# A change to a kernel

A Trainium2 kernel in raw Bass. Each change is traced through the code before it is run; then its result is given, and at the end why.

## The inputs

From the reference program:

~~~python
D_MODEL = 1024
BATCH = 1
SEQ = 512
DEPTH = 4
CHUNK = 64
QBLOCK = 128
ROPE_THETA = 10000.0
EPS = 1e-6
N_MIXERS = 3
N_A = (DEPTH + 2) // 3
N_B = (DEPTH + 1) // 3
N_C = DEPTH // 3
A_WIDTH = D_MODEL
CONV_WIDTH = 3
B_HEADS = 16
B_HEAD_DIM = 64
B_WIDTH = B_HEADS * B_HEAD_DIM
IDX_HEADS = 8
IDX_DIM = 64
IDX_ROPE_DIM = 32
TOPK_MAX = 256
B_IN_COLS = 4 * B_WIDTH + IDX_HEADS * IDX_DIM + IDX_DIM + IDX_HEADS
C_HEADS = 16
C_Q_LORA = 384
C_KV_LORA = 256
C_NOPE = 64
C_ROPE = 32
C_V = 64
C_QK = C_NOPE + C_ROPE
C_WIDTH = C_HEADS * C_V
C_IN_COLS = C_Q_LORA + C_KV_LORA + C_ROPE + C_WIDTH
DEPTH_2 = 1
CTX_LEN = 256
GRID_W = 64
NA_HEADS = 8
HEAD_DIM = 64
NA_WIDTH = NA_HEADS * HEAD_DIM
NA_WIN_ROWS = 8
NA_WIN_COLS = 16
GM_GROUPS = 8
GM_CHUNK = 128
GM_WIDTH = D_MODEL // 2
GM_GROUP_DIM = GM_WIDTH // GM_GROUPS
PEER_HEADS = 8
PEER_N_KEYS = 128
PEER_EXPERTS = PEER_N_KEYS * PEER_N_KEYS
PEER_TOPK = 16
PEER_QDIM = 256
PEER_HALF = PEER_QDIM // 2
PEER_BLOCK = 128
def setup_inputs(seed=0):
    out = dict(first_inputs(seed))
    for name, value in second_inputs(seed + 1).items():
        if name != "x":
            out[name + "_2"] = value
    return out
def setup_inputs(seed=0):
    import zlib
    import numpy as np
    out = dict(_drawn_inputs(seed))
    spreads = {}
    factors = {'a_conv_b': 2.838,
     'b_norm': 4.298,
     'b_q_norm': 8.0,
     'b_k_norm': 8.0,
     'c_norm': 8.0,
     'c_q_lat_norm': 8.0,
     'c_kv_lat_norm': 8.0,
     'c_q_norm': 8.0,
     'c_k_norm': 8.0,
     'ctx_2': 8.0,
     'c_ctx_2': 5.755,
     'ada_b_2': 4.896,
     'norm1_g_2': 28.963,
     'norm2_g_2': 200.0,
     'na_rpb_2': 200.0,
     'gm_ln_g_2': 200.0,
     'gm_bs_2': 64.0,
     'w_proj_a_2': 3.868,
     'final_g_2': 180.287,
     'peer_u_2': 2.773}
    for name, (base, spread) in spreads.items():
        noise = np.random.default_rng([zlib.crc32(name.encode()), seed]).standard_normal(out[name].shape)
        drawn = base * np.exp(spread * noise) if base else spread * noise
        out[name] = __import__('jax').numpy.asarray(drawn.astype(out[name].dtype))
    for name, factor in factors.items():
        out[name] = (out[name] * factor).astype(out[name].dtype)
    return out
~~~

## The kernel

This version passes the check below. Parts that the changes do not touch are left out, as marked.

~~~python
import concourse.bass as bass
from concourse import mybir
from contextlib import ExitStack
P = 128
D = 1024
S = 512
KT = D // P
NT = S // P
SLOT = 4096
NEG = -1.0e30
TAKEN = -3.0e38
EPS = 1e-6
# ... lines 13 to 16 left out
C_HEADS, C_NOPE, C_ROPE = 16, 64, 32
C_QK = C_NOPE + C_ROPE
# ... lines 19 to 41 left out
CHUNK = {}
# ... lines 43 to 69 left out
def half(name, m):
# ... lines 71 to 92 left out
ROWS = {"b_qk": (0, 128), "c_qk": (128, 192), "gm_ln": (320, 512)}
N_ROWS = 832
def build(nc, wstream, cols_d, const_d, rows_d, pos_d, x_d, ctx_d, rpb_d, ws_d, out_d):
# ... lines 96 to 102 left out
    AX = mybir.AxisListType.X
    ds = bass.ds
    with ExitStack() as ctx:
# ... lines 106 to 116 left out
        rows = sb("rows", [P, N_ROWS])
        posi = sb("posi", [P, NT], i32)
        posf = sb("posf", [P, NT])
        trig = sb("trig", [P, 4, NT, 32])
        rs = sb("rs", [P, 2, S])
        ada = sb("ada", [P, 2, 48])
        small = sb("small", [P, 512])
        WORK = 32900
        def rounded(name, at, *shape):
            with ExitStack() as under:
                if at:
                    under.enter_context(nc.sbuf_tensor("under_" + name, [P, at], f32))
# ... lines 129 to 139 left out
        work = sb("work", [P, WORK])
        bank = ctx.enter_context(nc.psum_tensor("bank", [P, 8, 512], f32))
        def area(at, *shape):
            n = 1
            for k in shape:
                n *= k
            assert at + n <= WORK, (at, n)
            flat = work[:, at:at + n]
            if len(shape) == 1:
                return flat
            names = "abcd"[:len(shape)]
            return flat.rearrange("p (" + " ".join(names) + ") -> p " + " ".join(names),
                                  **{k: v for k, v in zip(names, shape)})
# ... lines 153 to 165 left out
        def signal(name):
            if name not in sems:
                sems[name] = sem(name)
            return sems[name]
# ... lines 170 to 198 left out
        def uq_dst(m, t):
            return C_QKT[:, t, 4 * m:4 * m + 4, :]
        def uk_dst(m, t):
            return C_QKT[:, t, 16 + 8 * m:24 + 8 * m, 0:C_NOPE]
        def uv_dst(m, t):
            return C_VT[:, t, m * 512:(m + 1) * 512]
        NORMS = ["a0", "b", "c", "a1", "d1", "d2", "final"]
# ... lines 206 to 208 left out
        B_QK = area(0, NT, 2048)
# ... lines 210 to 213 left out
        B_FREE = 20768
        C_LAT = area(0, NT, LAT)
        C_Z = area(5248, KT, S)
        C_QKT = area(9344, NT, 2 * C_HEADS, C_QK)
        C_VT = area(28800, NT, 1024)
        C_FREE = 21632
        work_y = area(0, KT, S)
        squares = area(16384, KT, S)
        conv_c = area(4096, 2, 512)
# ... lines 223 to 234 stand in the diff
                self.rounded = {"b": b_out_rounded, "c": c_out_rounded}[tag]
                self.q, self.k, self.v, self.z, self.bias, self.scale, self.tag = q, k, v, z, bias, scale, tag
                self.steps = 16 * NT
                self.units = 16 // group
                self.unit_steps = NT * group
                self.score_banks = (0, 1, 6)[:ahead]
                self.qF = area(at, 2, S)
                self.kF = area(at + 1024, 2, S)
                self.pT = area(at + 2048, 2, S)
                self.p = area(p_at, NT, S)
                st = small[:, 0:48].rearrange("p (u s t) -> p u s t", u=2, s=6)
# ... lines 246 to 251 stand in the diff
                    return x[0:self.dim, h % 2, :]
                return x[64 * (h % 2):64 * (h % 2) + 64, h // 2 % 2, :]
            def unit_at(self, n):
                w = (n + 6) // self.unit_steps
                return w if (n + 6) % self.unit_steps == 0 and w < self.units else None
        b_att = Attention(B_FREE, 16384, 64, 2, 3,
                          lambda t, w: B_QK[:, t, w * P:(w + 1) * P],
                          lambda t, w: B_QK[:, t, 1024 + w * P:1024 + (w + 1) * P],
# ... lines 260 to 264 left out
        c_att = Attention(C_FREE, 0, 96, 1, 2,
                          lambda t, w: C_QKT[:, t, w, :], lambda t, w: C_QKT[:, t, 16 + w, :],
                          lambda t, h: C_VT[:, t, h * 64:(h + 1) * 64],
                          C_Z, lambda qt, n: C_MASK[:, S - n:S], C_QK ** -0.5, "c")
# ... lines 269 to 290 left out
        na_st = small[:, 0:48].rearrange("p (u s t) -> p u s t", u=2, s=6)
        silu_c = small[:, 480:496]
        A1 = small[:, 256:272].rearrange("p (s k) -> p s k", s=2)
        A2 = small[:, 272:280]
        lat_st = small[:, 0:8].rearrange("p (a t) -> p a t", a=2)
        ln_st = small[:, 0:32].rearrange("p (s t) -> p s t", s=8)
# ... lines 297 to 327 left out
        def _(sp):
            for dst, src in [(xF[:, :, :], x_d), (cols[:, :], cols_d), (const[:, :], const_d),
                             (rows[:, :], rows_d), (posi[:, :], pos_d)]:
# ... lines 331 to 350 left out
            for s in range(2 * U_SLOTS):
# ... lines 352 to 355 left out
                else:
                    at = peer + 16 * (v // 8) + 8
                    sp.dma_start(ring[:, p, :].rearrange("p (k n) -> p k n", k=KT),
                                 wstream[at:at + KT].rearrange("k p n -> p k n")[:, :, v % 8 * 512:v % 8 * 512 + 512])\
# ... lines 360 to 373 left out
        def _(pe):
# ... lines 375 to 396 left out
            def norm(tag):
# ... lines 398 to 400 left out
                sq, done, turn = signal("norm_squared"), signal("norm_summed"), NORMS.index(tag)
# ... lines 402 to 404 left out
                else:
                    for k in range(KT):
                        pe.wait_ge(sq, KT * turn + k + 1)
# ... lines 408 to 443 left out
            def project_features(name, c0, n0, hi, lo, opening=None, free=(), between=None):
                made, used = signal("parts_made"), signal("parts_used")
                for m in range(2):
                    if m < len(free):
                        pe.wait_ge(signal(free[m][0]), free[m][1])
                    for j in range(4):
# ... lines 450 to 452 left out
                        fresh = opening is not None and m == 0 and j == 0
# ... lines 454 to 467 left out
            def token_chunk(c, p, ks, k_last, width, hi, lo, ready, opening=None):
                w = chunk_parts(c, len(ks), width)
                pe.wait_ge(signal("parts_made"), c + 1)
                for k in ks:
                    if opening is not None:
# ... lines 473 to 477 left out
                if opening is not None:
# ... lines 479 to 500 left out
            def index_scores():
# ... lines 502 to 514 left out
                for qt in range(1, NT):
                    for h in range(IDX_HEADS):
                        if n >= 4:
                            pe.wait_ge(relued, n - 3)
                        pe.matmul(bank[:, 2 + n % 4, 0:(qt + 1) * P], idx_q[0:64, h, qt * P:(qt + 1) * P],
                                  idx_k[0:64, 0:(qt + 1) * P], start=True, stop=True).then_inc(scored, 1)
                        n += 1
                pe.wait_ge(relued, n)
            def attention(a, modulated=()):
# ... lines 524 to 527 left out
                width = a.dim * a.group
# ... lines 529 to 535 left out
                def scores(n):
                    qt, size = n % NT, (n % NT + 1) * P
# ... lines 538 to 541 left out
                    pe.matmul(bank[:, a.score_banks[n % a.ahead], 0:size], a.operand(a.qF, n)[:, qt * P:(qt + 1) * P],
                              a.operand(a.kF, n)[:, 0:size], start=True, stop=True).then_inc(scored, 1)
# ... lines 544 to 560 left out
                for n in range(-6, a.steps):
                    if n >= 0 and n + a.ahead < a.steps:
                        scores(n + a.ahead)
                    if a.unit_at(n) is not None:
# ... lines 565 to 635 left out
            def norm_context():
                sq, done = signal("ctx_squared"), signal("ctx_summed")
                pe.wait_ge(signal("conv_convolved"), 16)
                for k in range(KT):
                    pe.wait_ge(sq, k + 1)
# ... lines 641 to 674 left out
            def neighbourhood():
                shifted, scored = signal("n_shifted"), signal("n_scored")
                scaled, turned, moved = signal("n_scaled"), signal("n_p_turned"), signal("n_p_moved")
                summed, taken = signal("n_summed"), signal("n_o_taken")
                def scores(n):
                    h, qt = n // NT, n % NT
                    half = slice(64 * (h % 2), 64 * (h % 2) + 64)
                    q = D_QF[half, h // 2, qt * P:(qt + 1) * P]
                    near = D_KF[half, h // 2, 0:S].rearrange("p (r c) -> p r c", r=8)
                    if n >= 3:
                        pe.wait_ge(shifted, n - 2)
                    pe.matmul(bank[:, n % 3, 0:256].rearrange("p (r c) -> p r c", r=8), q,
                              near[:, :, KEY_COL[qt]:KEY_COL[qt] + 32], start=True, stop=True)
                    pe.matmul(bank[:, n % 3, 256:512], q, D_KF[half, h // 2, S:S + CTX],
# ... lines 689 to 697 left out
                def values(n):
# ... lines 699 to 704 left out
                    half = slice(64 * (h % 2), 64 * (h % 2) + 64)
                    tiles = (2 * qt, 2 * qt + 1, 8, 9)
                    for j, kt in enumerate(tiles):
                        mm = pe.matmul(bank[half, 6 + h // 2 % 2, qt * P:(qt + 1) * P], D_V[:, kt, h * 64:h * 64 + 64],
# ... lines 709 to 869 left out
            attention(b_att)
# ... lines 871 to 874 left out
            attention(c_att, ADA_BESIDE)
# ... lines 876 to 892 left out
        def _(act):
            meet = Meeting(act)
            order = Order(act, "act")
            act.wait_ge(loaded, 80)
            def tables():
# ... lines 898 to 904 stand in the diff
                    if tag in FUSED:
                        act.wait_ge(signal("residual_added"), KT * (NORMS.index(tag) - 1) + k + 1)
                    if tag == "final":
                        act.wait_ge(signal("v_added"), k + 1)
                    act.activation((squares if tag in FUSED else hF)[:, k, :], xF[:, k, :], ACT.Square).then_inc(sq, 1)
                act.wait_ge(done, NORMS.index(tag) + 1)
                act.activation(rs[:, 0, :], bank[:, 0, :], ACT.Sqrt, scale=1.0 / D, bias=eps).then_inc(root, 1)
                if tag in ("a0", "b", "c", "a1"):
                    round_input(tag)
                if tag == "a0":
                    tables()
                if tag in ("d1", "d2"):
                    c, before = (0, 0) if tag == "d1" else (24, KT)
                    for k in range(KT):
                        act.wait_ge(signal("norm_scaled"), before + k + 1)
# ... lines 920 to 931 left out
            def conv_in(name):
                ready, done = signal("parts_used"), signal("conv_convolved")
                gate_c, gate_z = signal("conv_gate_c"), signal("conv_gate_z")
                before, c0 = 8 * (name == "a_in1"), CHUNK[name]
                def round_y(m):
                    act.wait_ge(done, before + m + 1)
                    act.activation(rest[:, m, :], work_y[:, m, :], ACT.Copy).then_inc(signal("rounded"), 1)
                def body(i):
                    for p in range(2):
                        m = 2 * i + p
                        act.wait_ge(ready, c0 + 4 * m + 1)
                        if not first(i):
                            act.wait_ge(done, before + m - 1)
# ... lines 945 to 953 left out
            def take_tokens(name, dst, widths, flip=0):
                ready, by_act = signal(name + "_ready"), signal(name + "_by_act")
                for m, width in enumerate(widths):
                    for t in (0, 1):
                        act.wait_ge(ready, 3 * m + t + 1)
                        act.activation(*shaped(dst(m, t), bank[:, 4 * ((half(name, m) + flip) % 2) + t, 0:width]),
                                       ACT.Copy).then_inc(by_act, 1)
            def take_alone(name, dst, widths, per, flip=0):
                ready, by_act = signal(name + "_ready"), signal(name + "_by_act")
                for m, width in enumerate(widths):
                    for t in range(NT):
# ... lines 965 to 968 left out
                        act.activation(*shaped(dst(m, t), bank[:, 4 * ((half(name, m) + flip) % 2) + t, 0:width]),
# ... lines 970 to 974 left out
            def take_b(i, dst, column):
                ready, by_act = signal("b_in_ready"), signal("b_in_by_act")
                for p in range(2):
                    for t in range(NT):
                        if t < 3:
                            act.wait_ge(ready, 6 * (i - 1) + 3 * p + t + 1)
                        else:
# ... lines 982 to 993 stand in the diff
                turned, taken = signal("idx_turned"), signal("idx_turn_taken")
                scored, relued, added = signal("idx_scored"), signal("idx_relued"), signal("idx_added")
                for h in range(IDX_HEADS + 1):
                    act.wait_ge(turned, h + 1)
                    act.activation(idx_q[0:64, h, :] if h < IDX_HEADS else idx_k[0:64, :], bank[0:64, h % 2, :],
# ... lines 999 to 1006 left out
            def attention(a):
                turned, moved = signal(a.tag + "_qk_turned"), signal(a.tag + "_qk_moved")
                weighed, p_turned, p_moved = (signal(a.tag + x) for x in ("_weighed", "_p_turned", "_p_moved"))
                shifted, summed = signal(a.tag + "_shifted"), signal(a.tag + "_pv_summed")
                width = a.dim * a.group
                def move_qk(w):
                    for i, (b, x) in enumerate(((2, a.qF), (3, a.kF))):
                        act.wait_ge(turned, 2 * w + i + 1)
                        act.activation(x[0:width, w % 2, :], bank[0:width, b, :], ACT.Copy).then_inc(moved, 1)
# ... lines 1016 to 1022 stand in the diff
                    size = (n % NT + 1) * P
                    act.wait_ge(p_turned, n + 1)
                    if n >= 2:
                        act.wait_ge(summed, n - 1)
                    act.activation(a.pT[:, n % 2, 0:size], bank[:, 4 + n % 2, 0:size], ACT.Copy).then_inc(p_moved, 1)
# ... lines 1028 to 1030 left out
                for n in range(-6, a.steps):
# ... lines 1032 to 1035 left out
                    if a.unit_at(n) is not None:
# ... lines 1037 to 1043 left out
            def latents():
                squared = signal("lat_sq")
                act.wait_ge(signal("c_lat_by_act"), 4)
                act.wait_ge(signal("c_lat_by_dve"), 4)
                for t in range(NT):
                    act.activation(area(C_FREE, C_Q_LORA), C_LAT[:, t, 0:C_Q_LORA], ACT.Square,
                                   accum_out=lat_st[:, 0, t:t + 1])
                    ins = act.activation(area(C_FREE + 512, C_KV_LORA), C_LAT[:, t, 416:672], ACT.Square,
                                         accum_out=lat_st[:, 1, t:t + 1])
                    order(ins)
                act.activation(lat_st[:, 0, :], lat_st[:, 0, :], ACT.Sqrt, scale=1.0 / C_Q_LORA, bias=eps)
                act.activation(lat_st[:, 1, :], lat_st[:, 1, :], ACT.Sqrt, scale=1.0 / C_KV_LORA, bias=eps)\
                    .then_inc(squared, 1)
            def round_latents():
                for k in range(5):
                    act.wait_ge(signal("lat_turned"), k + 1)
                    gain = col("q_lat", k) if k < 3 else col("kv_lat", k - 3)
                    act.activation(lat_rounded[:, k, :], bank[:, (4 + k) % 8, :], ACT.Copy, scale=gain)\
                        .then_inc(signal("rounded"), 1)
            def norm_context():
                sq, done, root = signal("ctx_squared"), signal("ctx_summed"), signal("ctx_root")
                act.wait_ge(signal("ctx_and_ws_in"), 32)
                for k in range(KT):
                    act.activation(D_HC[:, k, :], D_CTX[:, k, :], ACT.Square).then_inc(sq, 1)
                act.wait_ge(done, 1)
                act.activation(rs[:, 0, 0:CTX], bank[:, 4, 0:CTX], ACT.Sqrt, scale=1.0 / D, bias=eps).then_inc(root, 1)
            def spread():
                act.wait_ge(signal("vn_centred"), 1)
                for t in range(NT):
                    ins = act.activation(D_P[:, 0, 0:S], D_GV[:, t, :], ACT.Square, accum_out=ln_st[:, 1, t:t + 1])
                    order(ins)
                act.activation(ln_st[:, 2, 0:4], ln_st[:, 1, 0:4], ACT.Sqrt, scale=1.0 / 512, bias=eps)\
# ... lines 1076 to 1106 left out
            def neighbourhood():
                weighed, turned, moved = signal("n_weighed"), signal("n_p_turned"), signal("n_p_moved")
                shifted, summed = signal("n_shifted"), signal("n_summed")
                def exps(n):
                    st = na_st[:, n // NT % 2]
                    qt = n % NT
                    act.wait_ge(shifted, n + 1)
                    act.activation(D_P[:, n % 3, :], D_P[:, n % 3, :], ACT.Exp, scale=0.125,
# ... lines 1115 to 1146 left out
            def hidden_units():
# ... lines 1148 to 1189 left out
                act.activation(R_BV, R_BV, ACT.Exp).then_inc(signal("r_exp"), 1)
# ... lines 1191 to 1219 left out
            norm("b")
            take_tokens("b_idx", lambda m, t: B_IDX[:, t, m * 512:m * 512 + [512, 72][m]], [512, 72])
            take_gate("b_in", "b_in", B_Z, [(j, j) for j in range(8)])
            index_scores()
# ... lines 1224 to 1233 stand in the diff
            norm("c")
            take_tokens("c_lat", lat_dst, [416, 256])
            latents()
            take_gate("c_z", "c_z0", C_Z, [(0, 0), (1, 1)])
            round_latents()
            take_gate("c_z", "c_z0", C_Z, [(2, 2), (3, 3)])
            take_tokens("c_uk", uk_dst, [512] * 2, 1)
# ... lines 1241 to 1251 stand in the diff
            act.dma_start(D_CTX, ctx_d).then_inc(signal("ctx_and_ws_in"), 16)
            act.dma_start(D_WS, ws_d).then_inc(signal("ctx_and_ws_in"), 16)
            norm("a1")
            conv_in("a_in1")
# ... lines 1256 to 1268 left out
        def _(dve):
# ... lines 1270 to 1273 left out
            def tables():
# ... lines 1275 to 1277 left out
                for n, at, c0 in ((32, "inv32", 0), (16, "inv16", 2)):
                    ang, turns, tmp = (area(2048 * j + 1024 * (n == 16), NT, n) for j in range(3))
                    for t in range(NT):
                        order(v.tensor_scalar(ang[:, t, :], cst(at), posf[:, t:t + 1], None, ALU.mult))
# ... lines 1282 to 1284 left out
                    for part in two_pi:
                        order(v.tensor_scalar(tmp, turns, part, None, ALU.mult))
                        order(v.tensor_tensor(ang, ang, tmp, ALU.subtract))
                    order(v.tensor_scalar(ang, ang, 3.1415925, -3.1415925, ALU.min, ALU.max))
                    v.tensor_copy(trig[:, c0 + 1, :, 0:n], ang).then_inc(signal("angles"), 1)
                    order(v.tensor_scalar(tmp, ang, -1.0, None, ALU.mult))
                    order(v.tensor_tensor(tmp, tmp, ang, ALU.max))
                    v.tensor_scalar(trig[:, c0, :, 0:n], tmp, -1.0, 1.5707963267948966, ALU.mult, ALU.add)\
# ... lines 1293 to 1296 left out
            def norm(tag, gain, ready=None):
# ... lines 1298 to 1306 left out
                for k in range(KT + late):
                    if k < KT:
                        ins = v.scalar_tensor_tensor(out=hF[:, k, :], in0=xF[:, k, :], scalar=gain(k),
# ... lines 1310 to 1359 left out
            def add_residual(name, tag):
                for m in range(2):
                    p = half(name, m)
# ... lines 1363 to 1370 left out
            def take_tokens(name, dst, widths, ends, flip=0):
                ready, by_dve = signal(name + "_ready"), signal(name + "_by_dve")
                for m, width in enumerate(widths):
                    for t in (2, 3):
                        if t == 2:
                            dve.wait_ge(ready, 3 * m + 3)
                        else:
                            dve.wait_ge(signal("parts_used"), CHUNK[name] + ends[m])
                        v.tensor_copy(*shaped(dst(m, t), bank[:, 4 * ((half(name, m) + flip) % 2) + t, 0:width]))\
                            .then_inc(by_dve, 1)
# ... lines 1381 to 1412 stand in the diff
                    qt, h = 1 + n // IDX_HEADS, n % IDX_HEADS
                    w = (qt + 1) * P
                    dve.wait_ge(relued, n + 1)
                    wi = B_IDX[:, qt, 576 + h:577 + h]
# ... lines 1417 to 1428 left out
            def selection():
                top = small[:, 0:24].rearrange("p (q k) -> p q k", q=3)
# ... lines 1431 to 1442 left out
            def attention(a, modulated=()):
                scored, biased, shifted = (signal(a.tag + x) for x in ("_scored", "_biased", "_shifted"))
                p_turned, summed, o_taken = (signal(a.tag + x) for x in ("_p_turned", "_pv_summed", "_o_taken"))
                weighed, scaled = signal(a.tag + "_weighed"), signal(a.tag + "_scaled")
                def bias(n):
                    u, qt, size = n // NT % 2, n % NT, (n % NT + 1) * P
                    dve.wait_ge(scored, n + 1)
                    if n >= 4:
                        dve.wait_ge(p_turned, n - 3)
                    v.tensor_tensor_reduce(out=a.p[:, qt, 0:size], in0=bank[:, a.score_banks[n % a.ahead], 0:size],
# ... lines 1453 to 1460 stand in the diff
                    order(v.reciprocal(a.rcp[:, u, qt:qt + 1], a.sum[:, u, qt:qt + 1]))
                    v.tensor_scalar(a.p[:, qt, 0:size], a.p[:, qt, 0:size], a.rcp[:, u, qt:qt + 1], None,
                                    ALU.mult).then_inc(scaled, 1)
                def finish(h):
                    half = a.rows_of(h)
                    dve.wait_ge(summed, NT * h + NT)
                    v.tensor_tensor(hF[half, h // 2, :], bank[half, 7, :], a.z[half, h // 2, :], ALU.mult)\
# ... lines 1468 to 1470 left out
                for first_steps in range(a.ahead):
                    bias(first_steps)
                    if first_steps:
                        scale(first_steps - 1)
                for n in range(a.steps):
# ... lines 1476 to 1484 left out
                    if n + a.ahead - 1 < a.steps:
                        scale(n + a.ahead - 1)
# ... lines 1487 to 1490 left out
            def latents():
# ... lines 1492 to 1498 left out
                for t in range(NT):
                    ins = v.tensor_copy(C_QKT[:, t, 16:32, C_NOPE:C_QK],
                                        C_LAT[:, t, C_Q_LORA:C_Q_LORA + C_ROPE].rearrange("p (a d) -> p a d", a=1)
                                        .broadcast_to([P, 16, C_ROPE]))
                ins.then_inc(signal("kr_spread"), 1)
                for k in range(5):
                    gain = col("q_lat", k) if k < 3 else col("kv_lat", k - 3)
                    dve.wait_ge(signal("rounded"), ROUND["lat"] + k + 1)
                    v.scalar_tensor_tensor(out=lat_rest[:, k, :], in0=bank[:, (4 + k) % 8, :], scalar=gain,
# ... lines 1508 to 1513 left out
            def take_modulation(m, b):
                b0 = COLS["ada_b"][0]
                dve.wait_ge(signal("ada_turned"), m + 1)
                v.tensor_tensor(ada[:, :, ds(4 * m, 4)], bank[:, b, 0:8].rearrange("p (j s) -> p s j", s=2),
                                cols[:, ds(b0 + 4 * m, 4)].rearrange("p (a j) -> p a j", a=1)
                                .broadcast_to([P, 2, 4]), ALU.add).then_inc(signal("ada_taken"), 1)
# ... lines 1520 to 1532 left out
            def spatial():
                dve.wait_ge(signal("d_q_taken"), GV_TAKEN)
                for t in range(NT):
                    ins = v.reduce_sum(ln_st[:, 0, t:t + 1], D_GV[:, t, :], AX)
# ... lines 1537 to 1543 left out
                ln = rows[:, ROWS["gm_ln"][0]:ROWS["gm_ln"][0] + 512]
# ... lines 1545 to 1554 left out
            def neighbourhood():
                scored, shifted, weighed = signal("n_scored"), signal("n_shifted"), signal("n_weighed")
                turned, summed, taken = signal("n_p_turned"), signal("n_summed"), signal("n_o_taken")
                bias_made, scaled = signal("n_bias"), signal("n_scaled")
                def scale(n):
# ... lines 1560 to 1564 left out
                def finish(h):
                    half = slice(64 * (h % 2), 64 * (h % 2) + 64)
                    dve.wait_ge(summed, NT * h + NT)
                    v.tensor_copy(hF[half, h // 2, :].rearrange("p (r t c) -> p t r c", r=8, t=NT),
                                  bank[half, 6 + h // 2 % 2, :].rearrange("p (t r c) -> p t r c", t=NT, r=8))\
                        .then_inc(taken, 1)
                def bias(n):
# ... lines 1572 to 1578 left out
                    order(v.tensor_tensor_reduce(out=D_P[:, n % 3, :], in0=bank[:, n % 3, :],
                                                 in1=D_BIAS[:, h % 2, BIAS_OF[qt], :], scale=1.0,
                                                 scalar=-3.0e38, op0=ALU.add, op1=ALU.max,
                                                 accum_out=st[:, 0, qt:qt + 1]))
                    v.tensor_scalar(st[:, 2, qt:qt + 1], st[:, 0, qt:qt + 1], -0.125, None,
                                    ALU.mult).then_inc(shifted, 1)
# ... lines 1585 to 1590 left out
                for n in range(last):
                    scale(n)
# ... lines 1593 to 1626 left out
            def top16(values, out, places):
                for half in range(2):
                    sl = slice(8 * half, 8 * half + 8)
                    for x, o, i in zip(values, out, places):
                        ins = v.max(o[:, sl], x)
                    order(ins)
                    for x, o, i in zip(values, out, places):
                        ins = v.max_index(i[:, sl], o[:, sl], x)
                    order(ins)
                    if half == 0:
                        for x, o, i in zip(values, out, places):
                            ins = v.match_replace(x, o[:, sl], x, TAKEN)
                        order(ins)
            def routing():
# ... lines 1641 to 1643 left out
                iota16 = cst("iota")[:, 0:16].rearrange("p (a j) -> p a j", a=1).broadcast_to([P, P, 16])
                for t in range(NT):
# ... lines 1646 to 1652 left out
                    ins = v.tensor_tensor(R_CAND[:, :, 0:16], sv[:, :, 0, 0:1].broadcast_to([P, 8, 16]),
                                          sv[:, :, 1, :], ALU.add)
                    for h in range(PEER_HEADS):
                        ins = v.tensor_tensor(
                            R_CAND[:, h, 16:136].rearrange("p (i j) -> p i j", i=15),
                            sv[:, h, 0, 1:16].rearrange("p (i a) -> p i a", a=1).broadcast_to([P, 15, 8]),
                            sv[:, h, 1, 0:8].rearrange("p (a j) -> p a j", a=1).broadcast_to([P, 15, 8]), ALU.add)
# ... lines 1660 to 1669 left out
                    ins = v.tensor_tensor(R_BV[:, t], R_BV[:, t], R_SUM[:, 0:8].rearrange("p (h a) -> p h a", a=1)
                                          .broadcast_to([P, 8, 16]), ALU.subtract)
# ... lines 1672 to 1674 left out
                    for s in range(2):
                        order(v.tensor_tensor(R_EQ, R_RF[:, s, :].rearrange("p (k a) -> p k a", a=1)
                                              .broadcast_to([P, P, 16]), iota16, ALU.is_equal))
                        for h in range(PEER_HEADS):
                            ins = v.tensor_tensor(R_EQ2[:, h * 16:(h + 1) * 16, :], R_EQ[:, h * 16:(h + 1) * 16, :],
                                                  sif[:, h, s, :].rearrange("p (a j) -> p a j", a=1)
                                                  .broadcast_to([P, 16, 16]), ALU.mult)
                        order(ins)
                        order(v.reduce_sum(R_E[:, t, s, :], R_EQ2, AX))
                dve.wait_ge(signal("r_exp"), 1)
                for t in range(NT):
                    order(v.reduce_sum(R_SUM[:, 0:8], R_BV[:, t], AX))
                    order(v.reciprocal(R_SUM[:, 8:16], R_SUM[:, 0:8]))
                    ins = v.tensor_tensor(R_E[:, t, 2, :].rearrange("p (h k) -> p h k", h=8), R_BV[:, t],
                                          R_SUM[:, 8:16].rearrange("p (h a) -> p h a", a=1)
                                          .broadcast_to([P, 8, 16]), ALU.mult)
# ... lines 1691 to 1693 left out
            def gate_marks():
                first_hot, second_hot, gated = signal("g_a_made"), signal("g_b_made"), signal("g_summed")
                def body(m):
                    for b in range(2):
# ... lines 1698 to 1705 left out
                        v.tensor_tensor(G_B[:, b], cst("iota").rearrange("p (a r) -> p a r", a=1)
                                        .broadcast_to([P, GC, N_KEYS]), e.broadcast_to([P, GC, N_KEYS]),
# ... lines 1708 to 1712 left out
            def outputs():
# ... lines 1714 to 1730 left out
                    body(i)
                for k in range(KT):
                    dve.wait_ge(signal("v_summed"), k + 1)
                    v.scalar_tensor_tensor(out=xF[:, k, :], in0=bank[:, k, :], scalar=ada[:, 0, 40 + k:41 + k],
# ... lines 1735 to 1740 stand in the diff
            take_tokens("b_idx", lambda m, t: B_IDX[:, t, m * 512:m * 512 + [512, 72][m]], [512, 72], [4, 6])
            dve.wait_ge(signal("b_idx_by_act"), 4)
# ... lines 1743 to 1749 stand in the diff
            index_scores()
# ... lines 1751 to 1771 stand in the diff
            attention(c_att, ADA_BESIDE)
            modulated_gains()
            add_residual("c_out", "a1")
            norm("a1", lambda k: col("a_norm1", k))
# ... lines 1776 to 1790 left out
        def _(pool):
# ... lines 1792 to 1802 left out
            def neighbourhood_operands():
                bias_made, shifted = signal("n_bias"), signal("n_shifted")
# ... lines 1805 to 1822 left out
                for qt in range(NT):
                    for r in range(8):
                        part = 32 * (r % 4)
                        pool.dma_start(D_V[part:part + 32, 2 * qt + r // 4, :],
                                       rows_[r, KEY_COL[qt]:KEY_COL[qt] + 32, :]).then_inc(operands, 16)
                for h in range(NA_HEADS):
# ... lines 1829 to 1831 left out
                    for v in range(3):
                        b = D_BIAS[:, h % 2, v, 0:256].rearrange("p (k c) -> p k c", c=32)
                        ins = g.tensor_tensor(b, b, D_MASK[:, v, :].rearrange("p (a c) -> p a c", a=1)
                                              .broadcast_to([P, 8, 32]), ALU.add)
# ... lines 1836 to 1838 left out
                    if h + 1 < NA_HEADS:
                        if h >= 1:
                            pool.wait_ge(shifted, NT * h)
# ... lines 1842 to 1900 left out
def _slots(w, chunk=512):
# ... lines 1902 to 1904 left out
    for c in range(0, n, chunk):
        part = w[:, c:c + chunk]
        part = part.reshape(k // P, P, part.shape[1]).transpose(1, 0, 2).reshape(P, -1)
        out.append(np.pad(part, ((0, 0), (0, SLOT - part.shape[1]))))
    return out
def _layout(inputs):
# ... lines 1911 to 1964 left out
    at = np.arange(P)
# ... lines 1966 to 1970 left out
    const = {"ident": np.eye(P), "ones": np.ones((P, P)),
             "diag": np.where((at[:, None] < 64) & (at[None] >= 64), NEG, 0.0),
             "inv32": np.tile(inv[0], (P, 1)), "inv16": np.tile(inv[1], (P, 1)),
             "iota": np.tile(at, (P, 1)), "colmask": np.concatenate([colmask, colmask]), "eps": np.full((P, 1), EPS)}
    const = np.concatenate([const[k] for k in CONST], 1).astype(np.float32)
    rows = np.concatenate([g["b_q_norm"][0], g["b_k_norm"][0], g["c_q_norm"][0], g["c_k_norm"][0],
                           g["gm_ln_g_2"][0]])
    rows = np.tile(rows, (P, 1))
    flat = np.pad(g["na_rpb_2"][0].reshape(NA_HEADS, -1), ((0, 0), (128, 128)))
    j = np.arange(16)
    where = 128 + (j[None, :, None] - (at // 64)[:, None, None]) * 31 + c[None, None, :] - (at % 64)[:, None, None] + 15
    rpb = flat[:, where].reshape(NA_HEADS, P, 1024)
    return {"wstream": np.stack(slots), "cols": cols, "const": const, "rows": rows,
# ... lines 1984 to 2002 left out
~~~

## The check

Each version is built for the chip and then run in the instruction-level simulator with its race detector on. The run must end, and the outputs must be finite and agree with the reference within bounds. A version can fail by a data race, a semaphore race, a deadlock, NaN or inf, wrong values, a read of memory that it has not written, or a refusal by the build. The simulator fills memory that was never written with NaN and refuses most reads of bytes that still belong to an earlier tile.

## Change 1, to the kernel above

~~~diff
--- before.py
+++ after.py
@@ -223,12 +223,20 @@
         conv_z = area(5120, 2, 512)
         conv_u = area(6144, 2, 514)
         conv_y = area(7172, 2, 512)
-        head_sq_c = area(0, 1536)
+        head_sq_c = [area(0, 1536), area(2688, 1536), area(21632, 1536)]
+        c_gains = small[:, 296:296 + C_NOPE]
         head_sq_b = area(16384, 1024)
         idx_rel = area(B_FREE, 2, S)
         idx_score = area(B_FREE + 1024, 3, S)
         idx_q = area(8192, IDX_HEADS, S)
-        idx_k = area(B_FREE + 2560, S)
+        idx_k = area(24192, S)
+        turn_b = area(23328, 6, 4, 32)
+        turn_c = area(24192, 2, NT, 4, 16)
+        def turns_b(part, t):
+            n = NT * part + t
+            if n < 6:
+                return [turn_b[:, n, j, :] for j in range(4)]
+            return [small[:, 296 + 32 * j:328 + 32 * j] for j in range(4)] if n == 6 else turns_b(0, 0)
         class Attention:
             def __init__(self, at, p_at, dim, group, ahead, q, k, v, z, bias, scale, tag):
                 self.dim, self.group, self.ahead = dim, group, ahead
@@ -246,6 +254,9 @@
                 self.mx, self.nm, self.sum, self.rcp = (st[:, :, j, :] for j in range(4))
             def rows_of(self, h):
                 return slice(64 * (h % 2), 64 * (h % 2) + 64)
+            def row_scale(self, n):
+                h, qt = n // NT, n % NT
+                return small[:, 128 + 16 * qt + h:129 + 16 * qt + h]
             def operand(self, x, n):
                 h = n // NT
                 if self.group == 1:
@@ -898,7 +909,7 @@
                 act.wait_ge(signal("angles"), 4)
                 for j in range(4):
                     n = 32 if j < 2 else 16
-                    act.activation(trig[:, j, :, 0:n], trig[:, j, :, 0:n], ACT.Sin)
+                    act.activation(trig[:, j, :, 0:n], trig[:, j, :, 0:n], ACT.Sin).then_inc(signal("turned_angles"), 1)
             def norm(tag):
                 sq, done, root = signal("norm_squared"), signal("norm_summed"), signal("norm_root")
                 for k in range(KT):
@@ -982,12 +993,15 @@
                             act.wait_ge(signal("parts_used"), CHUNK["b_in"] + 8 * i + 4 * p + 4)
                         act.activation(dst[:, t, ds(column + p * 512, 512)], bank[:, 4 * p + t, :], ACT.Copy)\
                             .then_inc(by_act, 1)
-            def square_heads(x, sq, before, sums, dim):
+            def square_heads(x, sq, before):
                 squared, reduced = signal("heads_squared"), signal("heads_reduced")
+                if before:
+                    act.wait_ge(reduced, NT * before)
                 for t in range(NT):
-                    if t >= 1:
-                        act.wait_ge(reduced, NT * before + t)
-                    act.activation(sq, x(t), ACT.Square).then_inc(squared, 1)
+                    if t >= len(sq):
+                        act.wait_ge(reduced, NT * before + t - len(sq) + 1)
+                    act.activation(sq[t % len(sq)], x(t), ACT.Square).then_inc(squared, 1)
+            def head_roots(before, sums, dim):
                 act.wait_ge(signal("heads_summed"), before + 1)
                 act.activation(sums, sums, ACT.Sqrt, scale=1.0 / dim, bias=eps).then_inc(signal("heads_root"), 1)
             def index_scores():
@@ -1016,7 +1030,7 @@
                 def exps(n):
                     u, qt, size = n // NT % 2, n % NT, (n % NT + 1) * P
                     act.wait_ge(shifted, n + 1)
-                    act.activation(a.p[:, qt, 0:size], a.p[:, qt, 0:size], ACT.Exp, scale=a.scale,
+                    act.activation(a.p[:, qt, 0:size], a.p[:, qt, 0:size], ACT.Exp, scale=a.row_scale(n),
                                    bias=a.nm[:, u, qt:qt + 1],
                                    accum_out=a.sum[:, u, qt:qt + 1]).then_inc(weighed, 1)
                 def move(n):
@@ -1224,10 +1238,12 @@
             take_b(1, B_QK, 0)
             act.wait_ge(signal("b_in_by_act"), 16)
             act.wait_ge(signal("idx_added"), 3 * IDX_HEADS)
-            square_heads(lambda t: B_QK[:, t, 0:1024], head_sq_b, 0, small[:, 0:64], 64)
+            square_heads(lambda t: B_QK[:, t, 0:1024], [head_sq_b], 0)
             take_b(2, B_QK, 1024)
             act.wait_ge(signal("b_in_by_act"), 24)
-            square_heads(lambda t: B_QK[:, t, 1024:2048], head_sq_b, 1, small[:, 64:128], 64)
+            square_heads(lambda t: B_QK[:, t, 1024:2048], [head_sq_b], 1)
+            head_roots(0, small[:, 0:64], 64)
+            head_roots(1, small[:, 64:128], 64)
             take_b(3, B_V, 0)
             meet()
             attention(b_att)
@@ -1241,11 +1257,13 @@
             act.wait_ge(signal("c_uk_by_act"), 4)
             act.wait_ge(signal("c_uk_by_dve"), 4)
             act.wait_ge(signal("kr_spread"), 1)
-            square_heads(lambda t: C_QKT[:, t, 16:32, :].rearrange("p h d -> p (h d)"), head_sq_c, 2, small[:, 64:128], C_QK)
+            square_heads(lambda t: C_QKT[:, t, 16:32, :].rearrange("p h d -> p (h d)"), head_sq_c[0:1], 2)
+            head_roots(2, small[:, 64:128], C_QK)
             take_alone("c_uq", uq_dst, [384] * 4, 2, 1)
             act.wait_ge(signal("c_uq_by_act"), 16)
-            square_heads(lambda t: C_QKT[:, t, 0:16, :].rearrange("p h d -> p (h d)"), head_sq_c, 3, small[:, 0:64], C_QK)
+            square_heads(lambda t: C_QKT[:, t, 0:16, :].rearrange("p h d -> p (h d)"), head_sq_c, 3)
             take_gate("c_z", "c_z1", C_Z, [(4 + j, 4 + j) for j in range(4)])
+            head_roots(3, small[:, 0:64], C_QK)
             take_alone("c_uv", uv_dst, [512] * 2, 1)
             meet()
             attention(c_att)
@@ -1381,32 +1399,41 @@
             def rope(x, half, c, *tmp):
                 heads = x.shape[1]
                 x1, x2 = x[:, :, 0:half], x[:, :, half:2 * half]
-                cos, sin = (y.rearrange("p (a d) -> p a d", a=1).broadcast_to([P, heads, half]) for y in c)
+                c1, s2, c2, s1 = (y.rearrange("p (a d) -> p a d", a=1).broadcast_to([P, heads, half]) for y in c)
                 n = heads * half
                 t = [tmp[j % len(tmp)][:, j // len(tmp) * n:(j // len(tmp) + 1) * n].rearrange("p (h d) -> p h d", h=heads)
                      for j in range(4)]
-                v.tensor_tensor(t[0], x1, cos, ALU.mult)
-                v.tensor_tensor(t[1], x2, sin, ALU.mult)
-                v.tensor_tensor(t[2], x2, cos, ALU.mult)
-                order(v.tensor_tensor(t[3], x1, sin, ALU.mult))
+                v.tensor_tensor(t[0], x1, c1, ALU.mult)
+                v.tensor_tensor(t[1], x2, s2, ALU.mult)
+                v.tensor_tensor(t[2], x2, c2, ALU.mult)
+                order(v.tensor_tensor(t[3], x1, s1, ALU.mult))
                 v.tensor_tensor(x1, t[0], t[1], ALU.subtract)
                 order(v.tensor_tensor(x2, t[2], t[3], ALU.add))
-            def head_norm(x, sq, dim, gain, before, at):
+            def plain(cos, sin):
+                return cos, sin, cos, sin
+            def with_gains(tables, cos, sin, gain, half):
+                g1, g2 = rows[:, gain:gain + half], rows[:, gain + half:gain + 2 * half]
+                for out, x, g in zip(tables, (cos, sin, cos, sin), (g1, g2, g2, g1)):
+                    ins = v.tensor_tensor(out, x, g, ALU.mult)
+                return ins
+            def head_sums(sq, before, at):
                 squared, reduced = signal("heads_squared"), signal("heads_reduced")
                 for t in range(NT):
                     dve.wait_ge(squared, NT * before + t + 1)
-                    ins = v.reduce_sum(small[:, at + 16 * t:at + 16 * t + 16],
-                                       sq.rearrange("p (h d) -> p h d", h=16), AX).then_inc(reduced, 1)
+                    v.reduce_sum(small[:, at + 16 * t:at + 16 * t + 16],
+                                 sq(t).rearrange("p (h d) -> p h d", h=16), AX).then_inc(reduced, 1)
                 dve.wait_ge(reduced, NT * before + NT)
                 dve.sem_inc(signal("heads_summed"), 1)
+            def head_roots(before, at, scale=None):
                 dve.wait_ge(signal("heads_root"), before + 1)
                 order(v.reciprocal(small[:, 128 + at:192 + at], small[:, at:at + 64]))
+                if scale is not None:
+                    order(v.tensor_scalar(small[:, 128 + at:192 + at], small[:, 128 + at:192 + at], scale, None, ALU.mult))
+            def times_roots(x, at, dim, gain=None):
                 for t in range(NT):
                     r = small[:, 128 + at + 16 * t:128 + at + 16 * t + 16]
                     order(v.tensor_tensor(x(t), x(t), r.rearrange("p (h a) -> p h a", a=1)
                                           .broadcast_to([P, 16, dim]), ALU.mult))
-                    g = rows[:, gain:gain + dim].rearrange("p (a d) -> p a d", a=1)
-                    order(v.tensor_tensor(x(t), x(t), g.broadcast_to([P, 16, dim]), ALU.mult))
             def index_scores():
                 relued, added = signal("idx_relued"), signal("idx_added")
                 for n in range(3 * IDX_HEADS):
@@ -1453,8 +1480,8 @@
                                            in1=a.bias(qt, size), scale=1.0, scalar=-3.0e38, op0=ALU.add,
                                            op1=ALU.max, accum_out=a.mx[:, u, qt:qt + 1]).then_inc(biased, 1)
                     dve.wait_ge(biased, n + 1)
-                    v.tensor_scalar(a.nm[:, u, qt:qt + 1], a.mx[:, u, qt:qt + 1], -a.scale, None,
-                                    ALU.mult).then_inc(shifted, 1)
+                    v.tensor_scalar(a.nm[:, u, qt:qt + 1], a.mx[:, u, qt:qt + 1], a.row_scale(n), -1.0,
+                                    ALU.mult, ALU.mult).then_inc(shifted, 1)
                 def scale(n):
                     u, qt, size = n // NT % 2, n % NT, (n % NT + 1) * P
                     dve.wait_ge(weighed, n + 1)
@@ -1735,6 +1762,10 @@
                                            in1=xF[:, k, :], op0=ALU.mult, op1=ALU.add).then_inc(signal("v_added"), 1)
             tables()
             norm("a0", lambda k: col("a_norm0", k))
+            dve.wait_ge(signal("turned_angles"), 4)
+            for part in range(2):
+                for t in range(NT - part):
+                    with_gains(turns_b(part, t), trig[:, 0, t, :], trig[:, 1, t, :], ROWS["b_qk"][0] + 64 * part, 32)
             conv_in("a_in0", 0)
             add_residual("a_out0", "b")
             norm("b", lambda k: col("b_norm", k))
@@ -1743,7 +1774,7 @@
             dve.wait_ge(signal("b_idx_by_dve"), 4)
             for t in range(NT):
                 rope(B_IDX[:, t, 0:576].rearrange("p (h d) -> p h d", h=9)[:, :, 0:32], 16,
-                     (trig[:, 2, t, 0:16], trig[:, 3, t, 0:16]), area(B_FREE, 576))
+                     plain(trig[:, 2, t, 0:16], trig[:, 3, t, 0:16]), area(B_FREE, 576))
                 order(v.tensor_scalar(B_IDX[:, t, 576:584], B_IDX[:, t, 576:584],
                                       IDX_HEADS ** -0.5 * IDX_DIM ** -0.5, None, ALU.mult))
             dve.sem_inc(signal("idx_rotated"), 1)
@@ -1751,21 +1782,40 @@
             selection()
             for part in range(2):
                 x = lambda t: B_QK[:, t, 1024 * part:1024 * part + 1024].rearrange("p (h d) -> p h d", h=16)
-                head_norm(x, head_sq_b, 64, ROWS["b_qk"][0] + 64 * part, part, 64 * part)
+                head_sums(lambda t: head_sq_b, part, 64 * part)
                 for t in range(NT):
-                    rope(x(t), 32, (trig[:, 0, t, :], trig[:, 1, t, :]), area(17408, 1024), area(B_FREE, 1024))
+                    if part == 1 and t == NT - 1:
+                        order(with_gains(turns_b(part, t), trig[:, 0, t, :], trig[:, 1, t, :], ROWS["b_qk"][0] + 64, 32))
+                    rope(x(t), 32, turns_b(part, t), area(17408, 1024), area(B_FREE, 1024))
+                if part == 1:
+                    head_roots(0, 0, b_att.scale)
+                    head_roots(1, 64)
+                    times_roots(x, 64, 64)
             meet()
             attention(b_att)
             add_residual("b_out", "c")
             norm("c", lambda k: col("c_norm", k))
+            for part in range(2):
+                for t in range(NT):
+                    with_gains([turn_c[:, part, t, j, :] for j in range(4)], trig[:, 2, t, 0:16], trig[:, 3, t, 0:16],
+                               ROWS["c_qk"][0] + C_QK * part + C_NOPE, 16)
+            c_q, c_k = (rows[:, ROWS["c_qk"][0] + C_QK * j:ROWS["c_qk"][0] + C_QK * j + C_NOPE] for j in range(2))
+            order(v.tensor_tensor(c_gains, c_q, c_k, ALU.mult))
             take_tokens("c_lat", lat_dst, [416, 256], [4, 6])
             latents()
             take_tokens("c_uk", uk_dst, [512] * 2, [1, 2], 1)
             for part in (1, 0):
                 x = lambda t: C_QKT[:, t, 16 * part:16 * part + 16, :]
-                head_norm(x, head_sq_c, C_QK, ROWS["c_qk"][0] + C_QK * part, 3 - part, 64 * part)
+                head_sums(lambda t: head_sq_c[t % 3 if part == 0 else 0], 3 - part, 64 * part)
                 for t in range(NT):
-                    rope(x(t)[:, :, C_NOPE:C_QK], 16, (trig[:, 2, t, 0:16], trig[:, 3, t, 0:16]), area(1536, 1024))
+                    rope(x(t)[:, :, C_NOPE:C_QK], 16, [turn_c[:, part, t, j, :] for j in range(4)], area(1536, 1024))
+                head_roots(3 - part, 64 * part, None if part else c_att.scale)
+                if part:
+                    times_roots(x, 64, C_QK)
+                    g = c_gains.rearrange("p (a d) -> p a d", a=1).broadcast_to([P, 16, C_NOPE])
+                    for t in range(NT):
+                        ins = v.tensor_tensor(x(t)[:, :, 0:C_NOPE], x(t)[:, :, 0:C_NOPE], g, ALU.mult)
+                    order(ins)
             v.memset(C_MASK[:, 0:S - P], 0.0)
             order(v.tensor_copy(C_MASK[:, S - P:S], diag))
             meet()
~~~

### Trace

1. Hunks in order, no judgement.
- Buffers: `head_sq_c` becomes three areas, at 0, 2688 and 21632. New `c_gains` is `small[:, 296:360]`. `idx_k` moves from 23328 to 24192. New are `turn_b` (23328), `turn_c` (24192) and `turns_b`.
- `row_scale(n)` reads one column of `small[:, 128:192]`.
- ACT `tables` increments a new semaphore, `turned_angles`.
- ACT `square_heads` takes a list of buffers; the Sqrt is split into `head_roots`.
- ACT `exps` takes `scale=a.row_scale(n)`.
- ACT b and c sequences: the roots are deferred.
- DVE `rope` takes four tables. `plain`, `with_gains`, `head_sums`, `head_roots` and `times_roots` replace `head_norm`.
- DVE `bias` multiplies by the row scale and by -1.
- DVE main sequence: gain tables after `a0` and after norm `c`; new b and c loops.

2. Space in work. `turn_b` is 6·4·32 = 768, so 23328..24096. `idx_k` is 512, so 24192..24704. `turn_c` is 2·4·4·16 = 512, so 24192..24704. `idx_score` ends at 21792 + 1536 = 23328. Does `idx_k` meet `turn_b`? 24096 < 24192, so it does not. `turn_c` reuses `idx_k`'s bytes, but is written only after norm `c`, long after index scoring. b attention's pT is 20768 + 2048..23840 and overlaps `turn_b`; c attention's pT is 23680..24704 and overlaps `turn_c`. Both attentions follow `meet()`, which comes after the last rope. The b buffers at lines 210-213 and the rounded operands at 129-139 are left out, so whether another tenant sits at 23840..24704 cannot be shown.

3. `turned_angles`. DVE waits 4 after `norm("a0")`; ACT's `tables` makes four increments, j = 0..3, after `act.wait_ge(signal("angles"), 4)`. DVE's own `tables()` supplies angles twice per size, so 4, before the norm. Could ACT need later DVE work before its tables? In norm `a0` it runs `round_input(tag)` first, whose inputs come from the norm that DVE finishes before its wait. No cycle is seen. The new reads of trig are therefore ordered after Sin.

4. Table slots. The first loop writes part 0, t 0..3 (n = 0..3) and part 1, t 0..2 (n = 4, 5, 6). n = 6 goes to `small[:, 296:424]`; n = 7 maps to `turns_b(0, 0)`, slot 0. Is slot 0 overwritten while needed? Its reader is part 0, t = 0, which ends in `order(...)`; the rewrite at part 1, t = 3 follows and is itself ordered before its rope. Named uses of `small` are 0..128, 128..256, 256..280, 480..496 and `c_gains` at 296..360; only `c_gains` meets 296..424. Lines 270-296 are partly unseen.

5. Rope algebra. `with_gains` gives cos·g1, sin·g2, cos·g2, sin·g1; `rope` unpacks c1, s2, c2, s1. So x1' = x1·g1·cos − x2·g2·sin and x2' = x2·g2·cos + x1·g1·sin, which is rope after the gain. The root is one factor per head and commutes with rope. `plain` returns cos, sin, cos, sin, matching the old rotation. Temporaries: b has n = 512 with two buffers of 1024; c has 256·4 = 1024; idx has 144·4 = 576. All fit.

6. b handshake. ACT `square_heads(…, 0)`: t = 0 free, t = 1 waits reduced ≥ 1, t = 3 waits ≥ 3. DVE `head_sums(part 0)` waits squared 1..4, and reduced reaches 4. Second call: reduced ≥ 4 first, then t = 1 waits 4+1−1+1 = 5 and t = 3 waits 7. DVE ropes q only after squared = 4, so ACT has read all raw q. Then ACT `head_roots(0)` waits heads_summed ≥ 1 and `head_roots(1)` waits ≥ 2. DVE reaches both increments without needing a root, since its root waits now stand after the part 1 ropes. heads_root becomes 1, 2; DVE waits 1, 2. This closes without a cycle. The DVE page warns that program order alone does not make a read-after-write safe: the reduced wait, `order` on the reciprocal and `order` on the scale cover it here.

7. Is `small[:, 0:64]` shared with `selection()`'s top at 0:24? Selection precedes `head_sums` on DVE, and ACT's Sqrt is gated by heads_summed. Attention's st at 0:48 comes after `meet()`. The inverse roots at 128..256 are not in st.

8. c handshake, k first. before = 2: ACT waits reduced ≥ 8, writes `head_sq_c[0]`, and later trips wait 9..11. DVE reads index 0 for part 1. heads_summed 3, heads_root 3, DVE waits 3. Then q, before = 3: ACT waits reduced ≥ 12, fills buffers 0, 1, 2, and t = 3 waits 12+3−3+1 = 13, the reduction of t = 0. DVE uses `t % 3`, the same buffers. The Sqrt waits heads_summed ≥ 4, after the c_z1 gates; those, as printed, want PE work, and no printed DVE line waits between. No deadlock.

9. What do `head_sq_c[1]` (2688..4224) and `[2]` (21632..23168) overwrite? C_LAT is 4·672 = 2688, so it ends where the first begins. 2688..5248 and 21632..24192 each hold exactly 5·512, the size of `lat_rounded` and `lat_rest`, whose addresses are left out. If they lie there, the overwritten 1536 elements are k = 0..2, the q latents, and the kv latents k = 3, 4 begin at 4224 and 23168. The q latents' reader is c_uq, complete by `act.wait_ge(signal("c_uq_by_act"), 16)`. c_uv, still to come, uses the kv part. The rope temporary 1536..2560 touches none of the three squares.

10. c gains. k is multiplied over 96 columns by its root and over the 64 nope columns by `c_gains` = gq·gk, while q keeps raw nope columns. The rope columns carry each side's own gain from `ROWS["c_qk"][0] + 96·part + 64`. The dot product is right up to q's root. `c_gains` is ordered before use; the slot-6 table it overwrites was last read in b's rope.

11. Row scale. q's reciprocal is stored at 128 + 16t + h and multiplied by a.scale; `row_scale` reads 128 + 16·qt + h with h = n // NT. At n = 0 column 128, at n = 33 (h 8, qt 1) column 152, at n = 63 column 191. `bias` forms nm = −max·scale and Exp uses the same positive scale, so the shift matches; NEG stays hugely negative. Operand legality: the ScalarE page permits scale as a `[128,1]` pointer, and the VectorE page permits one pointer and one fp32 immediate. ACT's read of the column is ordered by `meet()` and shifted.

12. Weighing. No printed line shows a failure. The riskiest new access is `head_sq_c[1]` and `[2]` over latent-sized bytes, closed by the c_uq_by_act wait at 16; the unseen layout around 23328..24704 and `small[:, 296:424]` is the remaining doubt, with a collision there giving wrong values or a race. The forecast is a pass.

Verdict before the run: it passes the check (chance of passing: 85 in 100).

### Result

The version passed the check. It also gave the right result on a Trainium2 chip.

## Why change 1 passed

A near version failed with a data race:

~~~text
RaceCondition: Single-core race (core 0)
WRITE(work) without proper synchronization with prior op READ(work) which is DVE instruction #337, but this WRITE is only synchronized with DVE instructions through #336.
Prior Instruction I-12183 : DVE TensorReduce wait:S[heads_squared]>=4 out=[dt.float32@small_set+48:[[512, 128], [1, 16]]] in=[dt.float32@work_set+16384:[[32900, 128], [64, 16], [1, 64]]] op=AluOpType.add axis=AxisListType.X  update:S[heads_reduced]++1
[cut]
~~~

From that version to this one:

~~~diff
--- before.py
+++ after.py
@@ -996,4 +996,6 @@
             def square_heads(x, sq, before):
                 squared, reduced = signal("heads_squared"), signal("heads_reduced")
+                if before:
+                    act.wait_ge(reduced, NT * before)
                 for t in range(NT):
                     if t >= len(sq):
~~~

The easiest place to break is the single buffer `head_sq_b`, which ACT squares q heads into and then k heads into. Inside one call, `if t >= len(sq):` guards only trips 1 to 3, so trip 0 of the second call needs its own wait. That is `if before:` with `act.wait_ge(reduced, NT * before)`: for before = 1 it waits `heads_reduced` ≥ 4, so DVE's fourth `reduce_sum` of q squares has finished.

The near version lacks those two lines. Its message names the earlier reader as a DVE TensorReduce at `work_set+16384`, which is `head_sq_b`, waiting `S[heads_squared]>=4` and writing `small_set+48`: the t = 3 reduction of part 0. The later WRITE was ordered only through DVE #336, not #337. That write is cut off, but is likely the first Square of part 1. In the older `square_heads`, ACT's Sqrt with its `heads_summed` wait ended each call and came after all four reductions; moving it into `head_roots`, run after both calls, removed that protection, so the explicit wait carries the order.

The rule that a write to a reused buffer needs proper synchronization with its last reader is the message's; that engines run in parallel and synchronise only by semaphores is the Trainium skill's architecture page.

The trace in hindsight. Step 6 decided it: "Second call: reduced ≥ 4 first" is the wait whose absence races, though the closing step ranked the squares buffers 1 and 2 riskiest instead. Recounted, t = 1 waits 5 and t = 3 waits 7, as stated. Steps 2, 4 and 9 rested on left-out layout lines (the rounded operands, parts of `small`, and `lat_rounded` and `lat_rest`, whose addresses step 9 supposed); the pass shows no collision there that the simulator or its race detector caught, without showing where those areas lie. Step 8 relied on unseen PE work for `c_z1`; the run ended, so no deadlock followed. The result on the chip also settles that values agreed there.

To carry over. When a Sqrt or similar step with its own semaphore wait is moved out of a routine that refills one shared buffer, check what still orders the next call's first write after the previous call's last read.
